# A change to a kernel

A Trainium2 kernel in raw Bass. Each change is traced through the code before it is run; then its result is given, and at the end why.

## The inputs

From the reference program:

~~~python
D_MODEL = 1024
BATCH = 1
SEQ = 512
DEPTH = 2
N_A = max(1, DEPTH // 2)
N_B = DEPTH - N_A
HGRN_HEADS = 8
HGRN_DK = D_MODEL // HGRN_HEADS
HGRN_DV = D_MODEL // HGRN_HEADS
HGRN_FDIM = HGRN_HEADS * HGRN_DK
HGRN_CHUNK = 16
SB_HEADS = 8
SB_HEAD_DIM = 128
SB_DIM = SB_HEADS * SB_HEAD_DIM
SB_QBLOCK = 128
PEER_HEADS = 4
PEER_NKEYS = 128
PEER_N = PEER_NKEYS * PEER_NKEYS
PEER_DK = 256
PEER_TOPK = 16
PEER_TOKEN_BLOCK = 128
NORM_EPS = 1e-6
DEPTH_2 = 1
H_A = 4
DK_A = 128
DV_A = 128
W_A = H_A * DV_A
CONV_W = 4
CHUNK = 64
H_B = 4
R_KV = 128
DV_B = 128
W_B = H_B * DV_B
H_IDX = 8
D_IDX = 64
TOPK_MAX = 256
Q_BLOCK = 128
N_BUCKETS = 32
MAX_EXACT = 16
MAX_DIST = 128
EPS = 1e-6
SPLITS = (3 * W_A, W_A, H_A, H_A, H_B * R_KV, R_KV, W_B, H_IDX * D_IDX, D_IDX, H_IDX)
SPLIT_OFFSETS = (3072 // 2, 2048, 2052, 2056, 2568, 2696, 3208, 3720, 3784)
D_IN = 3792
_drawn_inputs = setup_inputs
def setup_inputs(seed=0):
    out = dict(first_inputs(seed))
    for name, value in second_inputs(seed + 1).items():
        if name != "x":
            out[name + "_2"] = value
    return out
def setup_inputs(seed=0):
    import zlib
    import numpy as np
    out = dict(_drawn_inputs(seed))
    spreads = {}
    factors = {'norm_mix_g': 5.547,
     'norm_ffn_g': 11.333,
     'hgrn_lb_logits': 3.596,
     'hgrn_onorm_g': 7.281,
     'kv_ada_b': 5.399,
     'kv_norm_g': 7.911,
     'final_norm_g': 2.695,
     'b_ada_2': 4.402,
     'g_gdn_2': 27.914,
     'g_kv_2': 8.0,
     'rel_bias_2': 2.828,
     'g_post_2': 10.834}
    for name, (base, spread) in spreads.items():
        noise = np.random.default_rng([zlib.crc32(name.encode()), seed]).standard_normal(out[name].shape)
        drawn = base * np.exp(spread * noise) if base else spread * noise
        out[name] = __import__('jax').numpy.asarray(drawn.astype(out[name].dtype))
    for name, factor in factors.items():
        out[name] = (out[name] * factor).astype(out[name].dtype)
    return out
~~~

## The kernel

This version passes the check below. Parts that the changes do not touch are left out, as marked.

~~~python
from contextlib import ExitStack
import concourse.bass as bass
from concourse import mybir
P = 128
T = 512
NT = T // P
D = 1024
ND = D // P
H = 8
CH = 16
NCH = P // CH
EPS = 1e-6
PH = 4
TOPK = 16
NKEYS = 128
NEXP = NKEYS * NKEYS
SLOTS = PH * TOPK
HA = 4
HB = 4
HI = 8
NSEL = 128
NB = 32
ZR = T + P
LEVELS = 7
NEG = -1.0e30
LOW = -3.0e38
WCOLS = 512
NRING = 3
# ... lines 29 to 35 stand in the diff
U32 = mybir.dt.uint32
ALU = mybir.AluOpType
ACT = mybir.ActivationFunctionType
AX = mybir.AxisListType
VEC = {}
_at = 0
for _name, _n in (("c", 8), ("c_2", 8), ("bias", 136), ("mix_g", 16), ("ffn_g", 16), ("kv_g", 8), ("lb", 16),
                  ("onorm_g", 8), ("pre_g", 8), ("conv", 48), ("gdn_g", 1), ("post_g", 8)):
    VEC[_name] = (_at, _n)
    _at += _n
NVEC = _at
MOD0, MOD1, MODK, MOD2, NMOD = 0, 48, 96, 112, 136
C_ID, C_ONE, C_GE, C_LE, C_LEV = 0, 1, 2, 3, 4
NCONST = C_LEV + LEVELS
class Chain:
    def __init__(self, eng, sem):
        self.eng, self.sem, self.n = eng, sem, 0
    def __call__(self, ins, but=0):
        self.n += 1
        ins.then_inc(self.sem, 1)
        if self.n > but:
            self.eng.wait_ge(self.sem, self.n - but)
# ... lines 58 to 73 left out
def build(nc, io, out, ctx):
    uses = {}
    def sbuf(stack, name, shape, dt=F32):
        uses[name] = uses.get(name, 0) + 1
        if uses[name] > 1:
            name = f"{name}_{uses[name]}"
        return stack.enter_context(nc.sbuf_tensor(name, shape, dt))
    spent = []
    def sems(stack, *names):
        some = [nc.alloc_semaphore(name=n) for n in names]
        stack.callback(spent.extend, some)
        return some
# ... lines 86 to 89 left out
    ps = ctx.enter_context(nc.psum_tensor("ps", [P, 8, 512], F32))
# ... lines 91 to 96 left out
    xT = sbuf(ctx, "xT", [P, ND, T])
    rows = sbuf(ctx, "rows", [P, 5, D])
    ring = sbuf(ctx, "ring", [P, NRING, ND, WCOLS])
    ident, ones = const[:, C_ID, :], const[:, C_ONE, :]
# ... lines 101 to 110 left out
    w_loaded = sems(ctx, *[f"w_loaded{i}" for i in range(NRING)])
    w_parts = []
    for i, s in enumerate(slabs):
        w_parts.append(16 * len(s[2]) + (w_parts[i - NRING] if i >= NRING else 0))
    def load_slab(eng, i):
# ... lines 116 to 118 left out
        src = io[name] if layer is None else io[name][layer]
        src = src.rearrange("(k p) n -> p k n", p=P)
        to = 0
        for a, n in parts:
            eng.dma_start(ring[:, i % NRING, :, to:to + n], src[:, :, a:a + n]).then_inc(w_loaded[i % NRING], 16)
            to += n
    def slab(i):
        return ring[:, i % NRING]
    vslabs = vector_plan()
    v_loaded = sems(ctx, *[f"v_loaded{i}" for i in range(NVRING)])
    def load_vslab(eng, i):
        if i < len(vslabs):
            name, layer, c = vslabs[i]
            src = io[name] if layer is None else io[name][layer]
            eng.dma_start(vring[:, i % NVRING], src.rearrange("(k p) n -> p k n", p=P)[:, :, c:c + VCOLS]).then_inc(
                v_loaded[i % NVRING], 16)
    NBANK = 6
    def project(name, slab_jobs, vectors=(), after=None, beside=None):
        jobs = [(i, job) for i, js in slab_jobs for job in js]
        order = {e: [n for n in range(len(jobs)) if jobs[n][1][1] == e] for e in ("act", "dve")}
# ... lines 139 to 142 left out
        with ExitStack() as st:
            filled, vector_done, part_sum, act_out, dve_out, dve_step, act_step = sems(
                st, *[name + x for x in ("_filled", "_vector", "_part_sum", "_act_out", "_dve_out", "_dve_step", "_act_step")])
            psums = sbuf(st, name + "_psums", [P, NPART, VCOLS]) if nv else None
            taken = {"act": act_out, "dve": dve_out}
            with nc.Block(no_gpsimd_drain=True) as block:
                @block.sync
                def _(sp):
                    for i, _ in slab_jobs:
                        n = last_job[i]
                        sp.wait_ge(filled, n + 1)
                        sp.wait_ge(taken[jobs[n][1][1]], order[jobs[n][1][1]].index(n) + 1)
                        load_slab(sp, i + NRING)
                    if nv and not jobs:
                        sp.wait_ge(part_sum, ND * (nv - 1))
# ... lines 158 to 160 left out
                def _(pool):
                    for m in range(nv):
                        pool.wait_ge(part_sum, ND * (m + 1))
                        load_vslab(pool, v0 + m + NVRING)
                @block.tensor
                def _(pe):
                    def vector_sums(a, b):
                        for m in range(a, b):
                            pe.wait_ge(part_sum, ND * (m + 1))
# ... lines 170 to 175 left out
                    for n, (i, (mms, eng, evac)) in enumerate(jobs):
                        if i != seen:
                            pe.wait_ge(w_loaded[i % NRING], w_parts[i])
                            seen = i
                        bank = ps[:, n % NBANK, :]
                        if n >= NBANK:
                            m = n - NBANK
                            e = jobs[m][1][1]
                            pe.wait_ge(taken[e], order[e].index(m) + 1)
# ... lines 185 to 203 left out
                def _(dve):
                    step = Chain(dve, dve_step)
                    def vector_parts(a, b):
                        for m in range(a, b):
# ... lines 208 to 212 left out
                            acc = psums[:, m % NPART, :]
                            for k in range(ND):
                                one, part = cond[:, k:k + 1], vring[:, i % NVRING, k, :]
# ... lines 216 to 249 left out
    def copy_out(dst):
        def evac(eng, bank, step):
            src = bank[:, :dst.free_size()] if len(dst.shape) == 2 else bank.rearrange("p (a b) -> p a b", b=dst.shape[2])
# ... lines 253 to 256 left out
    def func_out(dst, func, scale=1.0):
# ... lines 258 to 260 left out
    def norm_to_xT(name, mods, work=None):
        with ExitStack() as st:
# ... lines 263 to 269 left out
            with nc.Block(no_gpsimd_drain=True) as block:
                @block.scalar
                def _(act):
# ... lines 273 to 278 left out
                    for k in range(0, ND, 2):
                        act.wait_ge(turned, k + 1)
                        for i, (to, _, _, shift) in enumerate(mods):
                            nc.scalar.activation(to[:, k, :], ps[:, k, :], ACT.Identity, bias=shift[:, k:k + 1],
                                                 scale=norm_a[:, i, k:k + 1]).then_inc(act_out, 1)
# ... lines 284 to 311 left out
        def make(t, c0, tmp):
            def evac(eng, bank, step):
                step(eng.tensor_tensor(tmp[:, :], bank[:, :WCOLS], rows[:, row, c0:c0 + WCOLS], ALU.mult))
                return eng.tensor_tensor(h[:, t, c0:c0 + WCOLS], h[:, t, c0:c0 + WCOLS], tmp[:, :], ALU.add)
            return evac
        return make
    def project_back(name, key, row):
        with ExitStack() as st:
            tmp = sbuf(st, name + "_tmp", [P, WCOLS])
            make = add_gated(row)
            first = first_of[key]
# ... lines 323 to 328 left out
        nc.scalar.activation(x, x, ACT.Exp, scale=-0.5).then_inc(root_out, 1)
# ... lines 330 to 349 left out
    def make_rows():
        with ExitStack() as st:
            gp = sbuf(st, "gp", [P, ND])
            spread = sbuf(st, "spread", [P, 2, ND, P])
            diag_ready, summed, row_out, gp_ready = sems(st, "diag_ready", "summed", "row_out", "gp_ready")
# ... lines 355 to 382 left out
    def hgrn(q_all, f_all, v_all, g_all):
# ... lines 384 to 390 left out
        with stk:
# ... lines 392 to 397 left out
            NR = len(reach)
            qg, state, scores, kend = (tl[n] for n in names[12:])
# ... lines 400 to 414 left out
            with nc.Block(no_gpsimd_drain=True) as block:
                @block.scalar
                def _(act):
                    act.wait_ge(gates_ready, 1)
                    for t, k in schedule:
# ... lines 420 to 424 left out
                        elif k == EXPS:
# ... lines 426 to 429 left out
                            nc.scalar.activation(ke[p], ke[p], ACT.Exp).then_inc(exp_ready, 1)
                        elif k == TURN and t < NT - 1:
# ... lines 432 to 434 left out
                            nc.scalar.activation(kend, bank2(2), ACT.Copy).then_inc(kend_out, 1)
                        elif k == OUT:
                            act.wait_ge(o_done, t + 1)
                            nc.scalar.activation(o[t], bank2(4), ACT.Copy).then_inc(o_out, 1)
# ... lines 439 to 442 left out
                def _(pe):
                    for t, k in schedule:
                        p = t % 2
                        if REACH <= k < REACH + NCH:
# ... lines 447 to 450 left out
                            for a in range(H):
                                keys = CH * (c + 1)
# ... lines 453 to 455 left out
                            mm.then_inc(scored, 1)
# ... lines 457 to 464 left out
                        elif k == OUT:
# ... lines 466 to 470 left out
                            for a in range(H):
                                dst = ps[:, 4 + a // 4, P * (a % 4):P * (a % 4) + P]
# ... lines 473 to 484 left out
                def _(dve):
# ... lines 486 to 496 left out
                    for t, k in schedule:
                        p = t % 2
                        el = els[:, p]
                        if k == CUM:
# ... lines 501 to 505 left out
                            last = chunks(cum)[:, :, :, CH - 1:CH]
# ... lines 507 to 517 left out
                        elif REACH <= k <= REACH + NCH:
                            c = k - REACH
                            dst, src = reach[c % NR], reach[(c - 1) % NR]
# ... lines 521 to 524 left out
                            if c >= NR:
                                dve.wait_ge(scored, NCH * t + c - NR + 1)
# ... lines 527 to 535 left out
                        elif k == TURN:
                            dve.wait_ge(scored, NCH * (t + 1))
                            if t:
                                dve.wait_ge(o_done, t)
                            vec_e.copy_predicated(scores, upto.unsqueeze(1).broadcast_to([P, H, P]), bank2(0)).then_inc(masked, 1)
# ... lines 541 to 548 left out
                            else:
                                dve.sem_inc(qg_ready, 1)
# ... lines 551 to 569 left out
    def peer(l, row):
        with ExitStack() as st:
            xk = sbuf(st, "xk", [P, NT, D])
            norm_to_xT(f"p{l}", [(xT, v("ffn_g", 8 * l, 8), mod[:, 48 * l + 32:48 * l + 40], mod[:, 48 * l + 24:48 * l + 32])], work=xk)
            qr = sbuf(st, "qr", [P, 2 * PH, T])
            f = first_of[f"peer_q{l}"]
            keys = sbuf(st, "keys", [P, 2 * PH, NKEYS])
            sc = rows[:, 0, :].rearrange("p (g n) -> p g n", g=2 * PH)
            hot = sbuf(st, "hot", [P, SLOTS, TOPK])
            cand = hot[:].rearrange("p (h k) i -> p h (k i)", h=PH)
            iota16 = sbuf(st, "iota16", [P, TOPK])
            top = sbuf(st, "top", [P, 2 * PH, TOPK])
            topi = sbuf(st, "topi", [P, 2 * PH, TOPK], U32)
            topf = sbuf(st, "topf", [P, 2 * PH, TOPK])
            best = sbuf(st, "best", [P, PH, TOPK])
            flat = sbuf(st, "flat", [P, PH, TOPK], U32)
            part_i = sbuf(st, "part_i", [P, SLOTS], U32)
            part_f = sbuf(st, "part_f", [P, SLOTS])
# ... lines 588 to 610 stand in the diff
                def take():
                    if t == 0:
# ... lines 613 to 619 stand in the diff
                    last = len(some) - 1
                    for i, (vals, best_v, best_i) in enumerate(some):
                        step(ve.max(best_v[:, 0:8], vals), but=last)
                    for i, (vals, best_v, best_i) in enumerate(some):
                        step(ve.max_index(best_i[:, 0:8], best_v[:, 0:8], vals), but=last)
                    for i, (vals, best_v, best_i) in enumerate(some):
                        step(ve.match_replace(vals, best_v[:, 0:8], vals, LOW), but=last)
                    for i, (vals, best_v, best_i) in enumerate(some):
                        step(ve.max(best_v[:, 8:16], vals), but=last)
                    for i, (vals, best_v, best_i) in enumerate(some):
                        step(ve.max_index(best_i[:, 8:16], best_v[:, 8:16], vals), but=last - i)
                square = [P, TOPK, TOPK]
                def halves(a):
                    top16([(sc[:, g, :], top[:, g, :], topi[:, g, :]) for g in (2 * a, 2 * a + 1)])
                def pairs(a):
                    step(ve.tensor_copy(topf[:, 2 * a:2 * a + 2, :], topi[:, 2 * a:2 * a + 2, :]), but=1)
                    step(ve.tensor_tensor(cand[:, a, :].rearrange("p (i j) -> p i j", j=TOPK),
                                          top[:, 2 * a, :].unsqueeze(2).broadcast_to(square),
                                          top[:, 2 * a + 1, :].unsqueeze(1).broadcast_to(square), ALU.add))
                    top16([(cand[:, a, :], best[:, a, :], flat[:, a, :])])
                def name(a):
                    own = slice(TOPK * a, TOPK * a + TOPK)
                    for s, dst in ((0, e1), (1, e2)):
                        if s == 0:
                            step(ve.tensor_scalar(part_i[:, own], flat[:, a, :], 4, None, ALU.logical_shift_right))
                        else:
                            step(ve.tensor_scalar(part_i[:, own], flat[:, a, :], TOPK - 1, None, ALU.bitwise_and))
                        step(ve.tensor_copy(part_f[:, own], part_i[:, own]))
                        step(ve.tensor_tensor(hot[:, own, :], part_f[:, own].unsqueeze(2).broadcast_to(square),
                                              iota16[:].unsqueeze(1).broadcast_to(square), ALU.is_equal))
                        step(ve.tensor_tensor(hot[:, own, :], hot[:, own, :], topf[:, 2 * a + s, :].unsqueeze(1).broadcast_to(square),
                                              ALU.mult))
# ... lines 652 to 829 stand in the diff
        total = sum(wide)
        with ExitStack() as st:
            z, e, sp_ = (sbuf(st, "sb_" + x, [P, 2, total]) for x in ("z", "e", "sp"))
            keep = sbuf(st, "sb_keep", [P, total], I32)
            (made, z_out, keep_ready, small, logs, sp_ready, cs_done, z_sum, weights, o_done, o_out, dve_s, act_s) = sems(
                st, *["sb_s_" + x for x in ("made", "z_out", "keep", "small", "logs", "sp", "cs", "sum", "weights",
                                            "o_done", "o_out", "dve", "act")])
            def strip(b, n, m=None):
                m = n if m is None else m
                a = off[n] + P * (m - n)
                bank, at = a // 512, a % 512
                return ps[:, b + bank, at:at + wide[m]]
            def part(x, n, m=None):
# ... lines 843 to 846 left out
            with nc.Block(no_gpsimd_drain=True) as block:
                @block.tensor
                def _(pe):
                    def products(a):
# ... lines 851 to 855 left out
                        mm.then_inc(made, 1)
# ... lines 857 to 882 left out
                def _(act):
                    def finish(a):
                        act.wait_ge(z_sum, a + 1)
                        nc.scalar.activation(e[:, a % 2], e[:, a % 2], ACT.Exp).then_inc(weights, 1)
                    def take(a):
                        act.wait_ge(o_done, a + 1)
                        nc.scalar.activation(xT[:, a, :], ps[:, 6 + a % 2, :], ACT.Copy).then_inc(o_out, 1)
                    for a in range(H):
# ... lines 891 to 895 left out
                        nc.scalar.activation(sp_[:, a % 2], sp_[:, a % 2], ACT.Exp, scale=-1.0).then_inc(small, 1)
# ... lines 897 to 906 left out
                def _(dve):
# ... lines 908 to 913 left out
                    def take(a):
                        dve.wait_ge(made, a + 1)
                        if a >= 2:
                            dve.wait_ge(z_sum, a - 1)
                        nc.vector.copy_predicated(z[:, a % 2], keep[:], three(0)).then_inc(z_out, 1)
# ... lines 919 to 922 left out
                    def total_z(a):
# ... lines 924 to 926 left out
                        nc.vector.tensor_tensor(e[:, a % 2], z[:, a % 2], three(3), ALU.subtract).then_inc(z_sum, 1)
# ... lines 928 to 933 left out
    def second_block():
        with ExitStack() as st:
# ... lines 936 to 938 left out
            loaded, squared, root_in, root_mid, root_out = sems(st, "fn_loaded", "fn_squared", "fn_root_in", "fn_root_mid", "fn_root_out")
            with nc.Block(no_gpsimd_drain=True) as block:
                @block.sync
                def _(sp):
                    sp.dma_start(frow[:], io["rowvec"][0:1, 0:D].broadcast_to([P, D])).then_inc(loaded, 16)
# ... lines 944 to 951 left out
                def _(dve):
                    dve.wait_ge(squared, NT)
                    nc.vector.tensor_scalar(ss[:], ss[:], 1.0 / D, EPS, ALU.mult, ALU.add).then_inc(root_in, 1)
# ... lines 955 to 959 left out
        with ExitStack() as st:
# ... lines 961 to 965 left out
            with ExitStack() as st2:
# ... lines 967 to 976 left out
                brow_stored, bias_loaded = sems(st2, "brow_stored", "bias_loaded")
# ... lines 978 to 985 left out
    def in_second(qkv, z_a, z_b, ba, q_b, iq, ik, ckv, ckvT, iw, score, raw, tap, wik, gain_b, bias, brow, scratch,
# ... lines 987 to 1045 left out
        with ExitStack() as st:
            made, squared, normed, ckv_turned, dve_s, root_in, root_mid, root_out = sems(
# ... lines 1048 to 1097 left out
    def search(st, iq, ik, iw, score, njobs):
        rel = sbuf(st, "rel", [P, 2, T])
        m8 = sbuf(st, "m8", [P, NT, 8])
        pair_made, rel_out, rel_used, best8, dve_s = sems(st, "pair_made", "rel_out", "rel_used", "best8", "search_dve")
        pairs = [(t, a) for t in range(1, NT) for a in range(HI)]
        PER = 3
        FIRST = len(pairs) // PER
# ... lines 1105 to 1259 left out
    def delta(qkv, z_a, ba, gain_b):
        with ExitStack() as st:
# ... lines 1262 to 1334 left out
            MIX = LAST + 1
# ... lines 1336 to 1339 left out
            with nc.Block(no_gpsimd_drain=True) as block:
                @block.tensor
                def _(pe):
# ... lines 1343 to 1350 left out
                    for t, k in schedule:
# ... lines 1352 to 1407 left out
                                mm = nc.tensor.matmul(bank(t, 0)[:, a, :], tl["at"][:, a, :], tl["vn"][:, a, :], start=(t == 0),
                                                      stop=True)
# ... lines 1410 to 1415 left out
                        elif MIX <= k < MIX + 4:
                            part, half = (k - MIX) // 2, (k - MIX) % 2
# ... lines 1418 to 1425 left out
                def _(act):
                    nc.scalar.preload_act_table_set("natural_log_exp_and_others")
                    for t, k in schedule:
# ... lines 1429 to 1464 left out
                        elif k in (MIX + 1, MIX + 3):
                            part = (k - MIX) // 2
# ... lines 1467 to 1480 left out
                def _(dve):
# ... lines 1482 to 1487 left out
                    for t, k in schedule:
# ... lines 1489 to 1522 left out
                            ve.tensor_tensor(tl["at"], bank(t, 0), tl["decay"], ALU.mult)
                            ve.tensor_tensor(tl["qnT"], tl["qnT"], tl["erow"], ALU.mult)
                        elif k == EYE:
                            dve.wait_ge(sg["y"], L * u + 1)
                            ve.tensor_tensor(tl["xn"], eye, bank(t, 1), ALU.subtract).then_inc(sg["x"], 1)
# ... lines 1528 to 1532 left out
                        elif k in LEVEL and LEVEL[k][0] == "z":
# ... lines 1534 to 1538 left out
                            ve.tensor_tensor(tl["xt"], tl["xt"], bank(t, 0), ALU.subtract).then_inc(sg["x"], 1)
# ... lines 1540 to 1560 left out
                        elif k == MSUM:
# ... lines 1562 to 1564 left out
                            ve.tensor_scalar(one, one, 1.0 / D, EPS, ALU.mult, ALU.add).then_inc(sg["root_in"], 1)
                        elif k == FINAL:
                            dve.wait_ge(sg["root_out"], 3 * u + 3)
                            halves = [x.rearrange("p h x -> p (h x)") for x in (tl["lt"], tl["decay"])]
# ... lines 1569 to 1573 left out
                            ve.tensor_tensor(h[:, t, 512:1024], h[:, t, 512:1024], halves[1], ALU.add).then_inc(sg["ready"], 1)
    def first_loads():
        with ExitStack() as st:
            e = sbuf(st, "pre_e", [P, 2, 16])
            m = sbuf(st, "pre_m", [P, H])
            loaded, h_loaded, shifted, powers, dve_s, act_s = sems(
                st, "loaded", "h_loaded", "shifted", "powers", "pre_dve", "pre_act")
            with nc.Block(no_gpsimd_drain=True) as block:
                @block.sync
                def _(sp):
                    sp.dma_start(vec[:], io["vec"]).then_inc(loaded, 16)
                    sp.dma_start(const[:], io["const"]).then_inc(loaded, 16)
                    sp.dma_start(imask[:], io["imask"]).then_inc(loaded, 16)
                    sp.dma_start(h[:], io["x"][0].rearrange("(t p) d -> p t d", p=P)).then_inc(h_loaded, 16)
                    sp.wait_ge(loaded, 48)
                    sp.wait_ge(h_loaded, 16)
# ... lines 1590 to 1594 left out
                def _(act):
                    act.wait_ge(loaded, 48)
                    nc.scalar.activation(e[:, 0, :], v("c", 0, 16), ACT.Exp, scale=-1.0).then_inc(powers, 1)
                    act.wait_ge(shifted, 1)
                    nc.scalar.activation(e[:, 1, :], e[:, 1, :], ACT.Exp).then_inc(powers, 1)
                @block.vector
                def _(dve):
# ... lines 1602 to 1604 left out
                    nc.vector.tensor_tensor(
                        e[:, 1, :].rearrange("p (a b) -> p a b", b=H), v("lb").rearrange("p (a b) -> p a b", b=H),
                        m[:].unsqueeze(1).broadcast_to([P, 2, H]), ALU.subtract).then_inc(shifted, 1)
# ... lines 1608 to 1616 left out
    with ExitStack() as st:
# ... lines 1618 to 1621 left out
        with ExitStack() as st_v:
# ... lines 1623 to 1628 left out
            first = 2 * D // VCOLS
# ... lines 1630 to 1632 left out
            for part, i in enumerate(range(first_of["hgrn_in"], first_of["hgrn_out"])):
                if part < 4:
                    dst, func = (q_all, ACT.Silu) if part < 2 else (f_all, ACT.Sigmoid)
# ... lines 1636 to 1662 left out
                                        for t in range(NT)]) for g in range(2)]
                        + [(fq + g, [(by_column(P * j, xq), "act",
                                      func_out(qs_all[:, 4 * g + j, :], ACT.Copy, float(P) ** -0.5))
                                     for j in range(4)]) for g in range(2)])
            stick_breaking(k_all, vs_all, qs_all)
    project_back("sb_out", "sb_out", 2)
    peer(1, 3)
    recycle()
    second_block()
def kernel(**inputs):
    import numpy as np
    import concourse.bacc as bacc
    from concourse.bass_utils import run_bass_kernel_spmd
    a = {k: np.ascontiguousarray(x) for k, x in inputs.items()}
# ... lines 1677 to 1683 stand in the diff
             "lb": cols(a["hgrn_lb_logits"], 16), "onorm_g": cols(a["hgrn_onorm_g"], 8), "pre_g": cols(a["g_pre_2"], 8),
             "conv": cols(a["conv_w_2"], 48), "gdn_g": cols(a["g_gdn_2"], 1), "post_g": cols(a["g_post_2"], 8)}
# ... lines 1686 to 1691 stand in the diff
    nc = bacc.Bacc("TRN2", target_bir_lowering=False, num_devices=1)
    io = {k: nc.dram_tensor("in_" + k, x.shape, mybir.dt.from_np(x.dtype), kind="ExternalInput").ap()
          for k, x in arrays.items()}
    out = nc.dram_tensor("out", (1, T, D), F32, kind="ExternalOutput").ap()
    program(nc, io, out)
    r = run_bass_kernel_spmd(nc, [{"in_" + k: x for k, x in arrays.items()}], core_ids=[0])
    return r.results[0]["out"]
def shape_constants(np):
    p, f = np.arange(P)[:, None], np.arange(P)[None, :]
    const = [p == f, np.ones((P, P)), p >= f, p <= f]
    for k in range(LEVELS):
        b = 1 << k
        const.append((p // (2 * b) == f // (2 * b)) & (p // b % 2 == 0) & (f // b % 2 == 1))
    dist = np.maximum(T - 1 - np.arange(ZR), 0)
# ... lines 1706 to 1711 left out
~~~

## The check

Each version is built for the chip and then run in the instruction-level simulator with its race detector on. The run must end, and the outputs must be finite and agree with the reference within bounds. A version can fail by a data race, a semaphore race, a deadlock, NaN or inf, wrong values, a read of memory that it has not written, or a refusal by the build. The simulator fills memory that was never written with NaN and refuses most reads of bytes that still belong to an earlier tile.

## Change 1, to the kernel above

~~~diff
--- before.py
+++ after.py
@@ -29,7 +29,7 @@
 VCOLS = 256
 NVRING = 3
 NPART = 8
-GRING = 12
+GRING = 6
 NDIAG = 3
 F32 = mybir.dt.float32
 I32 = mybir.dt.int32
@@ -588,23 +588,36 @@
             e1 = sbuf(st, "e1", [P, SLOTS])
             e2 = sbuf(st, "e2", [P, SLOTS])
             psum4 = sbuf(st, "psum4", [P, PH])
-            idx = sbuf(st, "idx", [P, NT, SLOTS], U32)
-            gate = sbuf(st, "gate", [P, NT, SLOTS])
-            hid = sbuf(st, "hid", [P, SLOTS])
-            w = sbuf(st, "w", [P, SLOTS])
+            idx = sbuf(st, "idx", [P, 2, SLOTS], U32)
+            gate = sbuf(st, "gate", [P, 2, SLOTS])
+            hid = sbuf(st, "hid", [P, 2, SLOTS])
+            gelu_of = sbuf(st, "gelu", [P, NDIAG])
+            weight_of = sbuf(st, "w", [P, NDIAG])
             acc = sbuf(st, "acc", [P, D])
-            got = sbuf(st, "got", [P, GRING, D])
+            got = sbuf(st, "got", [P, GRING, 2, D])
             diag = sbuf(st, "diag", [P, NDIAG, P])
             landed = sems(st, *[f"landed{l}_{i}" for i in range(GRING)])
-            (keys_loaded, back, back_out, q_filled, q_out, scored, taken, routed, used_dve, used_pe, hid_ready, act_done, w_ready, diag_ready,
-             sum_out, best_ready, exps, dve_s, iota_ready) = sems(st, *[f"peer{l}_" + x for x in (
-                "keys", "back", "back_out", "q_filled", "q_out", "scored", "taken", "routed", "used_dve", "used_pe", "hid", "gelu", "w", "diag",
-                "sum_out", "best", "exps", "dve", "iota")])
-            tables = [io["peer_u"].rearrange("l n d -> (l n) d"), io["peer_v"].rearrange("l n d -> (l n) d")]
-            order = [(t, b, k) for t in range(NT) for b in range(2) for k in range(SLOTS)]
-            by_pe = [b == 1 and k % 3 != 0 for t, b, k in order]
-            pe_reads = [sum(by_pe[:n + 1]) for n in range(len(order))]
-            dve_reads = [n + 1 - pe_reads[n] for n in range(len(order))]
+            (keys_loaded, made, made_out, scored, taken, routed, dotted, gelu_done, w_done, diag_ready, used_pe, sum_out, best_ready,
+             exps, shared, dve_s, iota_ready) = sems(st, *[f"peer{l}_" + x for x in (
+                "keys", "made", "made_out", "scored", "taken", "routed", "dotted", "gelu", "w", "diag", "used_pe", "sum_out", "best",
+                "exps", "shared", "dve", "iota")])
+            table = io["peer_uv"].rearrange("l n d -> (l n) d")
+            order = [(t, k) for t in range(NT) for k in range(SLOTS)]
+            made_after = {}
+            for m in range(2 * PH):
+                made_after[4 * m + 2] = 4 + m
+            for m in range(2 * (NT - 1)):
+                made_after[4 * m + 4] = 4 + 2 * PH + m
+            queries_by = 4 + 2 * PH
+            rows_by = [2] + [queries_by + 2 * (t - 1) for t in range(1, NT)]
+            made_at = {}
+            for k in sorted(made_after):
+                made_at[made_after[k]] = len(made_at) + 4
+            SCORE_1 = 4 * (2 * PH - 1) + 6
+            def groups(t):
+                return [(a, a + 1) for a in range(PH)] if t == 0 else [(0, PH)]
+            def shared_by(t, a):
+                return a + 1 if t == 0 else PH + t
             def route(t, step):
                 ve = nc.vector
                 pieces = []
@@ -613,7 +626,7 @@
                         step.eng.wait_ge(iota_ready, 1)
                     step.eng.wait_ge(scored, t + 1)
                     ve.tensor_copy(sc.rearrange("p g n -> p (g n)"),
-                                   ps[:, 2 * (t % 2):2 * (t % 2) + 2, :].rearrange("p a b -> p (a b)")).then_inc(taken, 1)
+                                   ps[:, 0:2, :].rearrange("p a b -> p (a b)")).then_inc(taken, 1)
                     step.eng.wait_ge(taken, t + 1)
                 pieces.append(take)
                 def top16(some):
@@ -652,178 +665,178 @@
                         step(ve.tensor_reduce(dst[:, own], hot[:, own, :], AX.X, ALU.add))
                     step(ve.tensor_scalar(e1[:, own], e1[:, own], float(NKEYS), float(l * NEXP), ALU.mult, ALU.add))
                     step(ve.tensor_tensor(e1[:, own], e1[:, own], e2[:, own], ALU.add))
-                    ve.tensor_copy(idx[:, t, own], e1[:, own]).then_inc(routed, 1)
-                for a in range(PH):
-                    pieces += [lambda a=a: halves(a), lambda a=a: pairs(a), lambda a=a: name(a)]
-                def shift():
-                    step(ve.tensor_tensor(gate[:, t, :].rearrange("p (h k) -> p h k", h=PH), best[:],
-                                          best[:, :, 0:1].broadcast_to([P, PH, TOPK]), ALU.subtract))
-                    step.eng.sem_inc(best_ready, 1)
-                pieces.append(shift)
-                def softmax():
-                    step.eng.wait_ge(exps, t + 1)
-                    g4 = gate[:, t, :].rearrange("p (h k) -> p h k", h=PH)
-                    step(ve.tensor_reduce(psum4[:], g4, AX.X, ALU.add))
-                    step(ve.reciprocal(psum4[:], psum4[:]))
-                    step(ve.tensor_tensor(g4, g4, psum4[:].unsqueeze(2).broadcast_to([P, PH, TOPK]), ALU.mult))
-                pieces.append(softmax)
+                    ve.tensor_copy(idx[:, t % 2, own], e1[:, own]).then_inc(routed, 1)
+                def heads_of(a, b):
+                    return gate[:, t % 2, TOPK * a:TOPK * b].rearrange("p (h k) -> p h k", k=TOPK)
+                def shift(a, b):
+                    ve.tensor_tensor(heads_of(a, b), best[:, a:b, :], best[:, a:b, 0:1].broadcast_to([P, b - a, TOPK]),
+                                     ALU.subtract).then_inc(best_ready, 1)
+                def softmax(a, b):
+                    step.eng.wait_ge(exps, shared_by(t, a))
+                    step(ve.tensor_reduce(psum4[:, a:b], heads_of(a, b), AX.X, ALU.add))
+                    step(ve.reciprocal(psum4[:, a:b], psum4[:, a:b]))
+                    ve.tensor_tensor(heads_of(a, b), heads_of(a, b), psum4[:, a:b].unsqueeze(2).broadcast_to([P, b - a, TOPK]),
+                                     ALU.mult).then_inc(shared, 1)
+                if t == 0:
+                    for a in range(PH):
+                        pieces += [lambda a=a: halves(a), lambda a=a: pairs(a), lambda a=a: name(a), lambda a=a: shift(a, a + 1),
+                                   lambda a=a: softmax(a, a + 1)]
+                else:
+                    for a in range(PH):
+                        pieces += [lambda a=a: halves(a), lambda a=a: pairs(a), lambda a=a: name(a)]
+                    pieces += [lambda: shift(0, PH), lambda: softmax(0, PH)]
                 return pieces
+            FIRST = 6
+            LATER = 1 + 3 * PH + 2
+            piece_slots = {0: [k for k in range(1, SLOTS, 2)], 1: [4 * i + 1 for i in range(LATER)]}
+            def exps_after(t):
+                slots = {}
+                if t == 0:
+                    for a in range(1, PH):
+                        slots[piece_slots[0][5 * (a - 1) + 3]] = (0, a)
+                    at = piece_slots[0][5 * (PH - 1) + LATER - 2]
+                else:
+                    at = piece_slots[1][LATER - 2]
+                if t < NT - 1:
+                    slots[at] = (t + 1, 0)
+                return slots
             with nc.Block() as block:
                 @block.sync
                 def _(sp):
                     sp.dma_start(keys[:], io["keysT"][l].rearrange("g k n -> k g n")).then_inc(keys_loaded, 16)
                     for g in range(2):
-                        sp.wait_ge(q_filled, 2 + PH * (g + 1))
+                        sp.wait_ge(made, made_at[4 + PH * (g + 1) - 1] + 1)
                         load_slab(sp, f + g + NRING)
                     sp.wait_ge(keys_loaded, 16)
                 @block.tensor
                 def _(pe):
                     def scores(t):
-                        if t >= 2:
-                            pe.wait_ge(taken, t - 1)
+                        if t:
+                            pe.wait_ge(taken, t)
                         for g in range(2 * PH):
-                            mm = nc.tensor.matmul(ps[:, 2 * (t % 2) + g // 4, P * (g % 4):P * (g % 4) + P],
+                            mm = nc.tensor.matmul(ps[:, g // 4, P * (g % 4):P * (g % 4) + P],
                                                   qr[:, g, P * t:P * t + P], keys[:, g, :], start=True, stop=True)
                         mm.then_inc(scored, 1)
-                    for g in range(2):
-                        pe.wait_ge(w_loaded[(f + g) % NRING], w_parts[f + g])
-                        for j in range(PH):
+                    def make(m, j):
+                        if j >= 2:
+                            pe.wait_ge(made_out, j - 1)
+                        bank = 6 + j % 2
+                        if m < 2:
+                            pe.wait_ge(w_loaded[(f + m) % NRING], w_parts[f + m])
+                            for i in range(PH):
+                                for k in range(ND):
+                                    mm = nc.tensor.matmul(ps[:, bank, P * i:P * i + P], slab(f + m)[:, k, P * i:P * i + P],
+                                                          xT[:, k, 0:P], start=(k == 0), stop=(k == ND - 1))
+                        elif 4 <= m < queries_by:
+                            g = m - 4
                             for k in range(ND):
-                                mm = nc.tensor.matmul(ps[:, 6 + g, P * j:P * j + P], slab(f + g)[:, k, P * j:P * j + P],
-                                                      xT[:, k, 0:P], start=(k == 0), stop=(k == ND - 1))
-                        mm.then_inc(q_filled, 1)
+                                mm = nc.tensor.matmul(ps[:, bank, 0:T - P], slab(f + g // PH)[:, k, P * (g % PH):P * (g % PH) + P],
+                                                      xT[:, k, P:T], start=(k == 0), stop=(k == ND - 1))
+                        else:
+                            n = m - 2 if m < 4 else m - queries_by + 2
+                            for i in range(4):
+                                mm = nc.tensor.transpose(ps[:, bank, P * i:P * i + P],
+                                                         xT[:, 4 * (n % 2) + i, P * (n // 2):P * (n // 2) + P], ident)
+                        mm.then_inc(made, 1)
+                    make(0, 0)
+                    make(1, 1)
                     pe.wait_ge(keys_loaded, 16)
-                    pe.wait_ge(q_out, 2)
+                    pe.wait_ge(made_out, 2)
                     scores(0)
-                    for n in range(2 * NT):
-                        if n >= 2:
-                            pe.wait_ge(back_out, n - 1)
-                        for j in range(4):
-                            mm = nc.tensor.transpose(ps[:, 4 + n % 2, P * j:P * j + P],
-                                                     xT[:, 4 * (n % 2) + j, P * (n // 2):P * (n // 2) + P], ident)
-                        mm.then_inc(back, 1)
-                    for g in range(2 * PH):
-                        pe.wait_ge(q_out, 1 + g)
-                        for k in range(ND):
-                            mm = nc.tensor.matmul(ps[:, 6 + g % 2, 0:T - P], slab(f + g // PH)[:, k, P * (g % PH):P * (g % PH) + P],
-                                                  xT[:, k, P:T], start=(k == 0), stop=(k == ND - 1))
-                        mm.then_inc(q_filled, 1)
-                    pe.wait_ge(q_out, 2 + 2 * PH)
-                    scores(1)
-                    for n, (t, b, k) in enumerate(order):
-                        if not by_pe[n]:
-                            continue
-                        m = pe_reads[n] - 1
-                        first, last = k == 1, k in (SLOTS - 2, SLOTS - 1) and not any(by_pe[n + 1:n + 2])
-                        if first and t:
-                            pe.wait_ge(sum_out, t)
-                        elif first:
-                            pe.wait_ge(back_out, 2 * NT)
-                        pe.wait_ge(diag_ready, m + 1)
-                        pe.wait_ge(landed[n % GRING], 16 * (n // GRING + 1))
+                    make(2, 2)
+                    make(3, 3)
+                    for n, (t, k) in enumerate(order):
+                        if k == 0 and t >= 2:
+                            pe.wait_ge(sum_out, t - 1)
+                        pe.wait_ge(diag_ready, n + 1)
                         for g in range(2):
-                            mm = nc.tensor.matmul(ps[:, 4 + g, :], diag[:, m % NDIAG, :], got[:, n % GRING, 512 * g:512 * g + 512],
-                                                  start=first, stop=last)
+                            mm = nc.tensor.matmul(ps[:, 2 + 2 * (t % 2) + g, :], diag[:, n % NDIAG, :], got[:, n % GRING, 1, 512 * g:512 * g + 512],
+                                                  start=(k == 0), stop=(k == SLOTS - 1))
                         mm.then_inc(used_pe, 1)
-                        if last and t + 2 < NT:
-                            scores(t + 2)
+                        if t == 0 and k in made_after:
+                            make(made_after[k], made_at[made_after[k]])
+                        if t == 0 and k == SCORE_1:
+                            pe.wait_ge(made_out, made_at[queries_by - 1] + 1)
+                            scores(1)
+                        if 0 < t < NT - 1 and k == 0:
+                            scores(t + 1)
                 @block.gpsimd
                 def _(pool):
                     nc.gpsimd.iota(iota16[:], [[1, TOPK]], base=0, channel_multiplier=0,
                                    allow_small_or_imprecise_dtypes=True).then_inc(iota_ready, 1)
-                    for n, (t, b, k) in enumerate(order):
-                        if b == 0 and k % TOPK == 0:
+                    for n, (t, k) in enumerate(order):
+                        if k % TOPK == 0:
                             pool.wait_ge(routed, PH * t + k // TOPK + 1)
                         if n >= GRING:
-                            m = n - GRING
-                            pool.wait_ge(used_pe if by_pe[m] else used_dve, pe_reads[m] if by_pe[m] else dve_reads[m])
+                            pool.wait_ge(used_pe, n - GRING + 1)
                         nc.gpsimd.indirect_dma_start(
-                            out=got[:, n % GRING, :], out_offset=None, in_=tables[b],
-                            in_offset=bass.IndirectOffsetOnAxis(ap=idx[:, t, k:k + 1], axis=0),
+                            out=got[:, n % GRING].rearrange("p a d -> p (a d)"), out_offset=None, in_=table,
+                            in_offset=bass.IndirectOffsetOnAxis(ap=idx[:, t % 2, k:k + 1], axis=0),
                         ).then_inc(landed[n % GRING], 16)
                 @block.scalar
                 def _(act):
-                    def exp_gates(t):
-                        act.wait_ge(best_ready, t + 1)
-                        nc.scalar.activation(gate[:, t, :], gate[:, t, :], ACT.Exp).then_inc(exps, 1)
-                    def queries(m):
-                        act.wait_ge(q_filled, m + 1)
+                    def exp_gates(t, a):
+                        a0, a1 = groups(t)[a]
+                        act.wait_ge(best_ready, shared_by(t, a))
+                        part = gate[:, t % 2, TOPK * a0:TOPK * a1]
+                        nc.scalar.activation(part, part, ACT.Exp).then_inc(exps, 1)
+                    def take(m, j):
+                        act.wait_ge(made, j + 1)
+                        bank = 6 + j % 2
                         if m < 2:
-                            dst, src = qr[:, PH * m:PH * m + PH, 0:P], ps[:, 6 + m, :].rearrange("p (j x) -> p j x", j=PH)
+                            dst, src = qr[:, PH * m:PH * m + PH, 0:P], ps[:, bank, :].rearrange("p (j x) -> p j x", j=PH)
+                        elif 4 <= m < queries_by:
+                            dst, src = qr[:, m - 4, P:T], ps[:, bank, 0:T - P]
                         else:
-                            dst, src = qr[:, m - 2, P:T], ps[:, 6 + m % 2, 0:T - P]
-                        nc.scalar.activation(dst, src, ACT.Copy).then_inc(q_out, 1)
-                    for m in range(2):
-                        queries(m)
-                    for n in range(2 * NT):
-                        act.wait_ge(back, n + 1)
-                        nc.scalar.activation(xk[:, n // 2, 512 * (n % 2):512 * (n % 2) + 512], ps[:, 4 + n % 2, :],
-                                             ACT.Copy).then_inc(back_out, 1)
-                    for m in range(2, 2 + 2 * PH):
-                        queries(m)
-                    exp_gates(0)
-                    m = 0
-                    for t in range(NT):
-                        act.wait_ge(hid_ready, t + 1)
-                        nc.scalar.activation(hid[:], hid[:], ACT.Gelu).then_inc(act_done, 1)
-                        act.wait_ge(w_ready, t + 1)
-                        for k in range(SLOTS):
-                            if k % 3 == 0:
-                                continue
-                            if m >= NDIAG:
-                                act.wait_ge(used_pe, m - NDIAG + 1)
-                            nc.scalar.activation(diag[:, m % NDIAG, :], ident, ACT.Copy, scale=w[:, k:k + 1]).then_inc(diag_ready, 1)
-                            m += 1
-                        if t < NT - 1:
-                            exp_gates(t + 1)
+                            n = m - 2 if m < 4 else m - queries_by + 2
+                            dst, src = xk[:, n // 2, 512 * (n % 2):512 * (n % 2) + 512], ps[:, bank, :]
+                        nc.scalar.activation(dst, src, ACT.Copy).then_inc(made_out, 1)
+                    for m in range(4):
+                        take(m, m)
+                    exp_gates(0, 0)
+                    for n, (t, k) in enumerate(order):
+                        i = n % NDIAG
+                        if k % TOPK == 0 and (t == 0 or k == 0):
+                            act.wait_ge(shared, shared_by(t, k // TOPK))
+                        act.wait_ge(dotted, n + 1)
+                        nc.scalar.activation(gelu_of[:, i:i + 1], hid[:, t % 2, k:k + 1], ACT.Gelu).then_inc(gelu_done, 1)
+                        act.wait_ge(gelu_done, n + 1)
+                        nc.scalar.activation(weight_of[:, i:i + 1], gelu_of[:, i:i + 1], ACT.Copy, scale=gate[:, t % 2, k:k + 1]).then_inc(w_done, 1)
+                        if n >= NDIAG:
+                            act.wait_ge(used_pe, n - NDIAG + 1)
+                        act.wait_ge(w_done, n + 1)
+                        nc.scalar.activation(diag[:, i, :], ident, ACT.Copy, scale=weight_of[:, i:i + 1]).then_inc(diag_ready, 1)
+                        if t == 0 and k in made_after:
+                            take(made_after[k], made_at[made_after[k]])
+                        if k in exps_after(t):
+                            exp_gates(*exps_after(t)[k])
                 @block.vector
                 def _(dve):
                     step = Chain(dve, dve_s)
+                    def finish(t):
+                        bank = 2 + 2 * (t % 2)
+                        dve.wait_ge(used_pe, SLOTS * (t + 1))
+                        nc.vector.tensor_tensor(acc[:], ps[:, bank:bank + 2, :].rearrange("p a b -> p (a b)"), rows[:, row, :],
+                                                ALU.mult).then_inc(sum_out, 1)
+                        dve.wait_ge(sum_out, t + 1)
+                        step(nc.vector.tensor_tensor(h[:, t, :], h[:, t, :], acc[:], ALU.add))
                     pieces = route(0, step)
-                    share_first = pieces.pop()
-                    for piece in pieces[:4]:
+                    for piece in pieces[:FIRST]:
                         piece()
-                    pieces = pieces[4:]
-                    dve.wait_ge(back_out, 2 * NT)
-                    for n, (t, b, k) in enumerate(order):
-                        if (b, k) == (0, 0):
+                    pieces = pieces[FIRST:]
+                    for n, (t, k) in enumerate(order):
+                        if k == 0:
                             pieces += route(t + 1, step) if t < NT - 1 else []
-                        if (b, k) == (1, 0):
-                            if t == 0:
-                                share_first()
-                            dve.wait_ge(act_done, t + 1)
-                            nc.vector.tensor_tensor(w[:], hid[:], gate[:, t, :], ALU.mult).then_inc(w_ready, 1)
-                            dve.wait_ge(w_ready, t + 1)
-                        row_in = got[:, n % GRING, :]
-                        if not by_pe[n]:
-                            dve.wait_ge(landed[n % GRING], 16 * (n // GRING + 1))
-                        if b == 0:
-                            nc.vector.tensor_tensor_reduce(row_in, row_in, xk[:, t, :], 1.0, 0.0, ALU.mult, ALU.add,
-                                                           hid[:, k:k + 1]).then_inc(used_dve, 1)
-                            if k == SLOTS - 1:
-                                dve.wait_ge(used_dve, dve_reads[n])
-                                dve.sem_inc(hid_ready, 1)
-                        elif k == 0:
-                            nc.vector.tensor_scalar(acc[:], row_in, w[:, 0:1], None, ALU.mult).then_inc(used_dve, 1)
-                        elif not by_pe[n]:
-                            dve.wait_ge(used_dve, dve_reads[n] - 1)
-                            nc.vector.scalar_tensor_tensor(acc[:], row_in, w[:, k:k + 1], acc[:], ALU.mult,
-                                                           ALU.add).then_inc(used_dve, 1)
-                        early = t == 0 and k < 3 * (3 * PH)
-                        if (k % (3 if early else TOPK) == 1 if b == 0 else k % 3 == 1) and len(pieces) > 1:
+                            dve.wait_ge(made_out, made_at[rows_by[t] + 1] + 1 if t else rows_by[t] + 2)
+                        row_in = got[:, n % GRING, 0, :]
+                        dve.wait_ge(landed[n % GRING], 16 * (n // GRING + 1))
+                        nc.vector.tensor_tensor_reduce(row_in, row_in, xk[:, t, :], 1.0, 0.0, ALU.mult, ALU.add,
+                                                       hid[:, t % 2, k:k + 1]).then_inc(dotted, 1)
+                        if pieces and k in piece_slots[min(t, 1)]:
                             pieces.pop(0)()
-                        if (b, k) == (1, SLOTS - 1):
-                            while len(pieces) > 1:
-                                pieces.pop(0)()
-                            dve.wait_ge(used_dve, dve_reads[n])
-                            dve.wait_ge(used_pe, pe_reads[n])
-                            nc.vector.tensor_tensor(acc[:], acc[:], ps[:, 4:6, :].rearrange("p a b -> p (a b)"), ALU.add).then_inc(sum_out, 1)
-                            dve.wait_ge(sum_out, t + 1)
-                            step(nc.vector.tensor_tensor(acc[:], acc[:], rows[:, row, :], ALU.mult))
-                            step(nc.vector.tensor_tensor(h[:, t, :], h[:, t, :], acc[:], ALU.add))
-                            for piece in pieces:
-                                piece()
-                            pieces = []
+                        if t and k == 3:
+                            finish(t - 1)
+                    finish(NT - 1)
     def stick_breaking(k_all, vs_all, q_in):
         off = [0, 512, 1024, 896]
         wide = [T - P * n for n in range(NT)]
@@ -1677,7 +1690,7 @@
     def cols(x, n):
         return np.ascontiguousarray(x.reshape(n, P).T)
     arrays = {k: a[k] for k in ("x", "ada_w", "hgrn_w_in", "hgrn_w_out", "kv_ada_w", "kv_w", "sb_w_q", "sb_w_out",
-                                "peer_w_q", "peer_u", "peer_v", "w_ada_2", "w_in_2", "w_uv_2", "w_out_2")}
+                                "peer_w_q", "w_ada_2", "w_in_2", "w_uv_2", "w_out_2")}
     parts = {"c": cols(a["c"], 8), "c_2": cols(a["c_2"], 8),
              "bias": np.concatenate([cols(a["ada_b"], 96), cols(a["kv_ada_b"], 16), cols(a["b_ada_2"], 24)], 1),
              "mix_g": cols(a["norm_mix_g"], 16), "ffn_g": cols(a["norm_ffn_g"], 16), "kv_g": cols(a["kv_norm_g"], 8),
@@ -1686,6 +1699,7 @@
     arrays["vec"] = np.concatenate([parts[k] for k in VEC], 1)
     arrays["rowvec"] = np.concatenate([a["final_norm_g"].reshape(1, -1), a["g_kv_2"].reshape(1, -1),
                                        a["a_log_2"].reshape(1, -1), a["dt_bias_2"].reshape(1, -1)], 1)
+    arrays["peer_uv"] = np.concatenate([a["peer_u"], a["peer_v"]], 2)
     arrays["keysT"] = np.ascontiguousarray(a["peer_subkeys"].reshape(2, 2 * PH, NKEYS, P).transpose(0, 1, 3, 2))
     arrays.update(shape_constants(np))
     arrays["rel_bias"] = a["rel_bias_2"]
~~~

### Trace

1. The hunks, in order.
 - `GRING` goes 12 to 6.
 - Buffers in `peer`: `idx`, `gate` and `hid` get two slots. `gelu_of` and `weight_of` replace `w`. `got` becomes `[P, GRING, 2, D]`.
 - Semaphores become `made`, `made_out`, `dotted`, `gelu_done`, `w_done`, `shared` and others. The tables `made_after`, `made_at`, `rows_by` and `SCORE_1` are added.
 - `take` in `route` always reads banks 0 and 1. `idx` is indexed by `t % 2`. `shift` and `softmax` work per head for t = 0, all heads otherwise.
 - `FIRST`, `LATER`, `piece_slots` and `exps_after` are added.
 - The engine bodies: `make` uses banks 6/7, scores 0/1, sums 2 to 5. One gather per slot brings both table rows, ACT builds every diagonal, and PE does every weighted sum.
 - Host: `peer_uv` joins `peer_u` and `peer_v` on the last axis.

2. Space and table. `got` was 12·1024·4 = 49152 bytes per partition and is now 6·2·1024·4 = 49152. `idx` and `gate` shrink by 512 bytes each; `hid` grows by 256, `w` at 256 bytes becomes two buffers of 3 floats. The total falls. `peer_uv` rows hold 2048 floats, the width of `got[:, n % GRING]` flattened; half 0 is u and half 1 is v, as DVE and PE read them. Closed.

3. `made_at`. `made_after` has k = 2, 6, ..., 30 for m = 4..11 and k = 4, 8, ..., 24 for m = 12..17, with no key shared. Sorted, m = 4, 12, 5, 13, 6, 14, 7, 15, 8, 16, 9, 17, 10, 11 get j = 4..17. PE and ACT both use this table at the same k. `make` j waits for `made_out >= j - 1`, which is the take of j − 2, the same bank. Sync waits for 11 and 18, the last readers of the two slabs. Closed.

4. Does `xk` arrive before its dots? Tile 0 waits for 4 takes (m = 2, 3 at j = 2, 3). Tiles 1, 2, 3 wait for `made_at[13] + 1` = 8, `made_at[15] + 1` = 12, `made_at[17] + 1` = 16. Tile 1 comes from m = 12, 13 at j = 5, 7. Closed by `dve.wait_ge(made_out, ...)`.

5. Start-up. PE does `make(0, 0)` and `make(1, 1)`, waits `made_out` 2, then does `scores(0)`, which puts `scored` at 1. DVE runs six pieces: `take`, then `halves`, `pairs`, `name`, `shift`, `softmax` of head 0. The `shift` makes `best_ready` 1, ACT's `exp_gates(0, 0)` makes `exps` 1, and `softmax` makes `shared` 1. `routed` is 1, so Pool starts n = 0. No stall here.

6. The stream at n = 0..9. Pool at n = 6 waits `used_pe >= 1`. DVE waits `landed` and gives `dotted` n + 1. ACT makes the gelu, the weight and the diagonal, waiting `used_pe >= n - 2` when n ≥ 3. PE waits `diag_ready >= n + 1`. PE has no direct wait on `landed`; is its read of the v half ordered? DVE's wait on `landed` precedes `dotted`, which precedes `diag_ready`, so it is. Slot reuse waits for `used_pe`, which also follows the dot. Closed.

7. Is rewriting `weight_of[:, i]` at n safe against the diagonal of n − 3 reading it? Both are on ACT, and `act.wait_ge(gelu_done, n + 1)` stands between them. The PSUM page of the Trainium skill states that ScalarE's queue is strict FIFO, so the earlier diagonal is finished by then.

8. The two-slot buffers. `hid[:, t % 2, k]` is rewritten 128 slots later; the `landed` wait there follows `used_pe >= n - 5`, so ACT's old read is over. `gate` and `idx` of tile t + 1 are written in tile t. For t ≥ 1 the earliest name is at k = 13, after `finish(t - 1)` at k = 3 waited for `used_pe >= 64 * t`. Closed.

9. Head pieces in tile 0. After `FIRST = 6`, route(0) has 21 − 6 = 15 pieces left, and route(1) adds 15 at k = 0. `piece_slots[0]` is 1, 3, ..., 63, so piece index j runs at k = 2j + 1.
 - Head 1: halves 1, pairs 3, name 5, shift 7, softmax 9.
 - Head 2: shift 17, softmax 19. Head 3: shift 27, softmax 29.
 ACT's exps are at k = 7, 17, 27. For softmax at DVE k = 9, ACT must get through n = 7, which needs `dotted` 8 (present) and `used_pe` 5, available from PE. `routed` reaches 2, 3, 4 at k = 5, 15, 25, before Pool's 16, 32, 48. These all progress.

10. Next piece: index 15, at k = 31, is `take` of route(1). Its printed wait is `step.eng.wait_ge(scored, t + 1)`, with t = 1, so `scored >= 2`. When does PE give the second increment? `scores` has one `mm.then_inc(scored, 1)` per call. In tile 0 it is called only under `if t == 0 and k == SCORE_1`, where `SCORE_1 = 4 * (2 * PH - 1) + 6` = 4·7 + 6 = 34. So `scored` stays at 1 until PE has passed its matmuls of n = 34.

11. Can PE reach n = 34 while DVE stands after its dot of n = 31? DVE has issued dots 0..31, so `dotted` ends at 32. ACT at n = 32 passes `shared >= 3` (softmax of head 2 was at k = 19), then waits `dotted >= 33`. It never arrives, because DVE's dot 32 comes after the piece. `diag_ready` therefore stops at 32, and PE at n = 32 waits `diag_ready >= 33`. It cannot reach n = 34.

12. Is the position of piece 15 certain? The pop is `if pieces and k in piece_slots[min(t, 1)]`, and route(1) is appended at k = 0, so nothing skips. The ACT table agrees: `5 * (PH - 1) + LATER - 2` = 28 is the shift of route(1), i.e. 15 + 13, which puts its `take` at index 15. The take slot is 31 and the score slot is 34. The cycle is DVE (`scored` 2) → PE (`diag_ready` 33) → ACT (`dotted` 33) → DVE. Pool may land rows 32 and later, but no DMA supplies any of the three.

13. The remaining places. Sum banks are 2/3 for even tiles and 4/5 for odd ones; PE at tile 2 waits `sum_out >= 1`. `finish(t - 1)` at k = 3 reads the other pair than PE is writing. For t ≥ 1, `take` of t + 1 is at k = 1 while PE calls `scores(t + 1)` at its k = 0, which depends only on dot 0, issued earlier. Only tile 0 has the reversed order.

14. Weighing. Before k = 31 no race, bad operand or unwritten read was found. The circular wait has no alternative increment and holds on every schedule, in the first call of `peer`. The forecast is a deadlock at DVE's piece for k = 31 of tile 0.

Verdict before the run: it deadlocks (chance of passing: 3 in 100).

### Result

The version deadlocked.

~~~text
DeadlockException: Deadlock detected!
simulate(): machine quiescent with 32 timeline(s) still parked — deadlock:
  Core 0: PE waits for ACT, ACT waits for DVE, DVE waits for PE.
  Core 0: PE is stuck at I-3742 (Matmult, kernel.py:753): peer0_diag (Sem192) is 32 and must be >= 33. ACT I-5756 (Activation, kernel.py:808) would add 1, but comes 3 instructions after I-5751, 
~~~

## Trying a fix

Steps 10 to 12 found this: the message's `peer0_diag` at 32, needing 33, is PE at n = 32, short of `SCORE_1` = 34. The message is cut after I-5751. `scores(1)` must come by k = 31; k = 30 suits, since `make` builds the last query there first.

~~~diff
--- before.py
+++ after.py
@@ -614,5 +614,5 @@
             for k in sorted(made_after):
                 made_at[made_after[k]] = len(made_at) + 4
-            SCORE_1 = 4 * (2 * PH - 1) + 6
+            SCORE_1 = 4 * (2 * PH - 1) + 2
             def groups(t):
                 return [(a, a + 1) for a in range(PH)] if t == 0 else [(0, PH)]
~~~

With `SCORE_1` = 30, PE needs only dot 30, issued before DVE's wait at k = 31. `made_out` reaches 18 because ACT's take at k = 30 needs only `make` 17, which precedes `scores(1)`; `taken` is already 1. No buffer or count changes. Pieces then run at k = 31 to 59, with the exps at 57. The code beyond n = 32 has not yet run, so a hidden fault there is the main risk. Chance of passing: 85 in 100.

The patched version passed the check.

The run confirms that the deadlock is gone and shows no further fault; the patched version was not run on a chip. The patch cures the fault, giving up the four slots between the last query's `make` and `scores(1)`. By the code, dropping 31 and 33 from `piece_slots[0]` would also serve; that was not run. "needs only `make` 17" is too narrow: that `take` follows ACT's diagonal of n = 30, which needs `dotted` ≥ 31.

## Why change 1 failed

A wait placed in a hand-made schedule must be met by work that the producer can finish without anything the waiter issues later. Before the change, PE called `scores(1)` ahead of its loop over `order`, so that call needed no dot. The change moved it into the loop, behind the dots of n = 0 to 34, and DVE issues those of 32 to 34 only after its wait at k = 31. A chip would hang too: the code gives no other increment of these semaphores that could break the ring.

The trace in hindsight. The trace's forecast was right, and steps 10 to 12 decided it. One side step overstates: step 13 says `scores(t + 1)` "depends only on dot 0". It also waits `taken` ≥ t + 1, and PE at t = 2 first waits `sum_out` ≥ 1; both are met in the tile before, so its conclusion stands. Step 7 reads strict FIFO as completion of the earlier diagonal, an inference. The patched version keeps those lines and passed the race detector, which settles the checker's view only.

To carry over. When hand-placed pieces of work on several engines share one software pipeline, compare for each wait the slot where the waiter stalls with the slot where the producer signals. If the producer's slot needs work that the stalled engine issues only after that wait, the engines deadlock.
